# Two-layer hybrid of state-space scan and stick-breaking attention with paged cache

A Trainium2 kernel in Tile, and a series of changes to it. Each change is traced through the code, then its result is given.

The kernel runs two layers over 592 tokens, with the residual stream in eight [128, 592] SBUF tiles. `gemm` loads weights by DMA into `raw` tiles, `split` makes high and low float32r parts on ScalarE and VectorE, and `mm3` accumulates three products per k-tile into a pair of PSUM banks. Norm factors are computed by generators in `self.flows`, which `step` advances once per `mm3` matmul; while `self.hold` is true, finished pairs wait in `wait_done`. `pair_blocks` turns scores into weights with two Sigmoid activations, a reversed scan in `stay` and a multiply. The scheduler derives semaphores from tile accesses, gives a tile its slot at its first write and takes the slot back after the last access.

## The inputs

The reference program's inputs, by name, type and shape:

~~~text
x_prompt: float32 [1, 512, 1024]
x_sample: float32 [8, 8, 1024]
cache_k: float32 [2, 160, 128, 8, 64]
cache_v: float32 [2, 160, 128, 8, 64]
state_ssm: float32 [2, 8, 8, 64, 64]
state_conv: float32 [2, 8, 3, 768]
page_table: int32 [8, 16]
meta_tokens: float32 [16, 1024]
norm_ffn1: float32 [2, 1024]
ffn1_w_gu: float32 [2, 1024, 5632]
ffn1_w_down: float32 [2, 2816, 1024]
norm_mix: float32 [2, 1024]
w_in: float32 [2, 1024, 2824]
conv_w: float32 [2, 4, 768]
conv_b: float32 [2, 768]
dt_bias: float32 [2, 8]
A_log: float32 [2, 8]
D_skip: float32 [2, 8]
ssd_norm: float32 [2, 512]
q_norm: float32 [2, 64]
k_norm: float32 [2, 64]
sb_bias: float32 [2, 8]
sb_out_norm: float32 [2, 512]
w_out: float32 [2, 1024, 1024]
norm_ffn2: float32 [2, 1024]
ffn2_w_gu: float32 [2, 1024, 5632]
ffn2_w_down: float32 [2, 2816, 1024]
~~~

## The kernel

This version passes the check below. Parts that the changes do not touch are left out, as marked.

~~~python
from contextlib import ExitStack, contextmanager, nullcontext
import numpy as np
import concourse.bass as bass
import concourse.tile as tile
from concourse import mybir
F32 = mybir.dt.float32
F32R = mybir.dt.float32r
BF16 = mybir.dt.bfloat16
I32 = mybir.dt.int32
AF = mybir.ActivationFunctionType
ALU = mybir.AluOpType
PSUM = bass.MemoryType.PSUM
DRAM = bass.MemoryType.DRAM
D = 1024
KD = 8
DFF = 2816
NTOK = 592
NPHYS = 160
BIG = -30000.0
FAR = -1e20
CHUNKS = [(0, 16), (16, 128), (144, 128), (272, 128), (400, 128), (528, 64)]
def const_arrays():
# ... lines 23 to 27 left out
    c["ones"] = np.ones((128, 1))
    c["half"] = p[:, None] // 64 == np.arange(32)[None, :]
    o8 = np.zeros((128, 64))
    q64 = np.arange(64)
    same = q64[:, None] // 8 == q64[None, :] // 8
    o8[:64] = same
    c["one8"] = o8
    c["srep"] = p[:, None] % 32 == p[None, :] % 32
    a16 = np.arange(16)[None, :]
    c["sel16"] = (p[:, None] % 8 == a16 % 8) & (p[:, None] // 32 % 2 == a16 // 8)
    c["mko"] = ((p[:, None] // 8) % 4 == np.arange(4)[None, :])
    sm = np.zeros((128, 8))
    sm[:64] = q64[:, None] // 8 == np.arange(8)[None, :]
    c["seqm"] = sm
    dsel = np.zeros((128, 8))
    for h in range(8):
        dsel[h, h] = 1.0
        dsel[32 + h, h] = 1.0
    c["dsel"] = dsel
    c["koff"] = ((p % 8) * 16)[:, None]
    c["voff"] = ((p % 32) * 4)[:, None]
    c["mg"] = p[:, None] // 8 == a16
    c["mx"] = p[:, None] // 32 == np.arange(4)[None, :]
    c["kt16"] = np.broadcast_to(np.arange(16)[None, :], (128, 16))
    return {k: np.ascontiguousarray(v.reshape(128, -1)).astype(f) for k, v in c.items()}
def mask_arrays():
    p = np.arange(128)
    q64 = np.arange(64)
    same = q64[:, None] // 8 == q64[None, :] // 8
    m = {}
    m["id"] = np.eye(128)
    m["ns"] = np.where(p[None, :] < p[:, None], 0.0, FAR)
    m["nd"] = np.where(p[:, None] <= p[None, :], 0.0, BIG)
    r = p[:, None] % 32
    m["n4"] = np.where(np.arange(32)[None, :] < r, 0.0, BIG)
    n8s = np.zeros((128, 64))
    n8d = np.zeros((128, 64))
    n8s[:64] = np.where(same & (q64[None, :] < q64[:, None]), 0.0, BIG)
    n8s[64:] = n8s[:64]
    n8d[:64] = np.where(same & (q64[:, None] <= q64[None, :]), 0.0, BIG)
    m["n8s"] = n8s
    m["n8d"] = n8d
    m["tri"] = p[:, None] <= p[None, :]
    t8 = np.zeros((128, 64))
    t8[:64] = same & (q64[:, None] <= q64[None, :])
    m["tri8"] = t8
    return {k: v.astype(np.float32) for k, v in m.items()}
def pack(d):
    off, o = {}, 0
    for k, v in d.items():
        off[k] = (o, v.shape[1])
        o += v.shape[1]
    return off, np.ascontiguousarray(np.concatenate(list(d.values()), 1))
ORDER = "dts conv k z scan kfin vout P0-8 P8-10 P10-12 mix newk tail kout xload".split()
PRI = {"gemm": 508, "scan": 0, "kfin": 1140, "newk": 2458, "dts": 0, "gemm:k": 0, "gemm:conv": 199, "gemm:wo": 693, "tail": 799, "gemm:z": 1391}
UNIT = {
# ... lines 84 to 90 left out
class Kern:
    def __init__(self, tc, ctx, I, O, CA, CM):
        self.tc, self.nc, self.I, self.O = tc, tc.nc, I, O
        self.CA, self.CM = CA, CM
        pool = lambda name, bufs, **kw: ctx.enter_context(tc.tile_pool(name=name, bufs=bufs, **kw))
# ... lines 96 to 109 left out
    def cst(self, shape, name, dt=F32):
        return self.cp.tile(shape, dt, name=name)
    def act(self, name, shape=None, dt=F32):
        return self.ap.tile(shape or [128, NTOK], dt, name=name, tag="a")
    def tmp(self, name, shape=None, dt=F32):
        return self.tp.tile(shape or [128, 620], dt, name=name, tag="t")
    XTAGS = ["dec", "dec", "hx", "hx", "e2", "xd", "xe", "yt"]
    def hidden(self, name):
        self.nh = (getattr(self, "nh", 0) + 1) % 16
        if self.nh < 2:
            return self.kv.tile([128, NTOK], F32R, name=name, tag="kn", bufs=6)
        return self.ap.tile([128, NTOK], F32R, name=name, tag="a")
    def ssd(self, name, shape, tag=None):
        tag = tag or name
        return self.xp.tile(shape, F32, name=name, tag=tag, bufs=self.XTAGS.count(tag))
    def xtiles(self):
        self.X = [self.xp.tile([128, NTOK], F32, name=f"x{k}", tag=t, bufs=self.XTAGS.count(t))
                  for k, t in enumerate(self.XTAGS)]
    def half(self, name, dt=F32R, shape=None):
        return self.hp_.tile(shape or [128, NTOK], dt, name=name, tag="xh")
    def small(self, name, shape, dt=F32, bufs=None):
        return self.sm.tile(shape, dt, name=name, tag=name, bufs=bufs)
    WIDE, NARROW, PAST = ("g", "pm", "g", "pm", "g", "sc"), ("g",), ("sc", "pw", "po")
    def bank(self, name, shape=None, cycle=None):
        cycle = cycle or self.cycle
        self.turn += 1
        tag = cycle[self.turn % len(cycle)]
        pool = {"g": self.pg, "pm": self.pm}.get(tag, self.pq)
        return pool.tile(shape or [128, 512], F32, name=name, tag=tag)
    def pair(self, name, cycle=None):
        return [self.bank(f"{name}{h}", None, cycle) for h in range(2)]
    def own(self, tag, shape):
        return self.pq.tile(shape, F32, name=tag, tag=tag)
    def mis(self, shape, name="mis"):
        return self.pm.tile(shape, F32, name=name, tag="pm")
    @contextmanager
    def together(self, after=()):
# ... lines 147 to 163 left out
        for w in dict.fromkeys(need):
            self.tc.add_manual_dep(first, w, sync, reason="together")
        for i in self.after:
            self.tc.add_manual_dep(first, i.name, order, reason="together")
        for x, y in zip(g, g[1:]):
            self.tc.add_manual_dep(y, x.name, order, reason="together")
    def mm(self, *a, **k):
        if not self.grp:
            i = self.nc.tensor.matmul(*a, **k).ins
        else:
            with self.tc.high_priority(100000):
                i = self.nc.tensor.matmul(*a, **k).ins
        if self.grp is not None:
            self.grp.append(i)
        return i
    def cols(self, c0, n):
        self.c0, self.n = c0, n
        self.c1 = c0 + 2 * n
    def hv(self, t):
        return t[:, self.c0:self.c1].rearrange("p (a n) -> p a n", a=2)
    def each(self, ps, t):
        tv = self.hv(t)
        return [(ps[h][:, 0:self.n], tv[:, h, :]) for h in range(2)]
    def times_r(self, ps, t, P=128):
        tv, rv = self.hv(t), self.hv(self.R)
        for h in range(2):
            self.nc.vector.tensor_tensor(tv[0:P, h, :], ps[h][0:P, 0:self.n], rv[0:P, h, :], ALU.mult)
    def setup(self):
# ... lines 192 to 210 left out
        self.norm_end()
    def params(self, r0, names):
        nc, I = self.nc, self.I
        pr = self.tmp("prow")
# ... lines 215 to 230 left out
    def setup_rest(self):
# ... lines 232 to 256 left out
        self.hp = self.cst([128, 48], "hp")
        for i, nm in enumerate(("dt_bias", "A_log", "sb_bias")):
            nc.sync.dma_start(self.hp[:, i * 16:(i + 1) * 16],
                              I[nm].rearrange("l h -> (l h)").partition_broadcast(128))
        self.nA = self.cst([128, 16], "nA")
        nc.scalar.activation(self.nA, self.hp[:, 16:32], AF.Exp)
        nc.vector.tensor_scalar(self.nA, self.nA, -1.0, None, ALU.mult)
        self.nb = self.cst([128, 16], "nb")
        nc.vector.tensor_scalar(self.nb, self.hp[:, 32:48], -1.0, None, ALU.mult)
        self.b8 = self.cst([128, 16], "b8")
        nc.vector.tensor_scalar(self.b8, self.hp[:, 32:48], 8.0, None, ALU.mult)
        self.bq = self.cst([128, 8], "bq")
        for h in range(4):
            v = self.hp[32 * h:32 * h + 32, 32:48].rearrange("p (x h) -> p x h", h=4)[:, :, h]
            nc.vector.tensor_copy(self.bq[32 * h:32 * h + 32, 0:4], v)
            nc.vector.tensor_scalar(self.bq[32 * h:32 * h + 32, 4:8], v, -1.0, None, ALU.mult)
        self.bt4 = self.cst([128, 8], "bt4")
        for m in range(4):
            v = self.hp[32 * m:32 * m + 32, 32:48].rearrange("p (l m h) -> p l m h", l=2, h=2)[:, :, m, :]
            o = self.bt4[32 * m:32 * m + 32, :].rearrange("p (s l h) -> p s l h", s=2, l=2)
            nc.vector.tensor_copy(o[:, 0], v)
            nc.vector.tensor_scalar(o[:, 1], v, -1.0, None, ALU.mult)
        pti = self.tmp("pti", [128, 128], I32)
        nc.sync.dma_start(pti, I["page_table"].rearrange("b g -> (b g)").partition_broadcast(128))
        ptf, sel = self.tmp("ptf", [128, 128]), self.tmp("sel", [128, 128])
        nc.vector.tensor_copy(ptf, pti)
        kf = self.cst([128, 8], "kf")
        vf = self.cst([128, 32], "vf")
        for out, m in ((kf, self.c_mg), (vf, self.c_mx)):
            n, k = out.shape[1], m.shape[1]
            sv = sel.rearrange("p (a g) -> p a g", g=k)
            nc.vector.tensor_tensor(sv, ptf.rearrange("p (a g) -> p a g", g=k),
                                    m.unsqueeze(1).to_broadcast([128, n, k]), ALU.mult)
            while k > 1:
                k //= 2
                d = out.unsqueeze(2) if k == 1 else sv[:, :, 0:k]
                nc.vector.tensor_tensor(d, sv[:, :, 0:k], sv[:, :, k:2 * k], ALU.add)
        nc.vector.tensor_scalar(kf, kf, 128.0, self.c_koff, ALU.mult, ALU.add)
        nc.vector.tensor_scalar(vf, vf, 128.0, self.c_voff, ALU.mult, ALU.add)
        nc.vector.tensor_scalar(kf, kf, 0.5, None, ALU.mult)
        nc.vector.tensor_scalar(vf, vf, 0.5, None, ALU.mult)
        self.kidx, self.vidx = [], []
        for l in range(2):
            ki = self.cst([128, 8, 8], f"ki{l}", I32)
            nc.vector.scalar_tensor_tensor(ki, kf.unsqueeze(2).to_broadcast([128, 8, 8]), float(l * NPHYS * 64),
                                           self.c_kt16[:, 0:8].unsqueeze(1).to_broadcast([128, 8, 8]),
                                           ALU.add, ALU.add)
            vi = self.cst([128, 32, 2], f"vi{l}", I32)
            nc.vector.scalar_tensor_tensor(vi, vf.unsqueeze(2).to_broadcast([128, 32, 2]), float(l * NPHYS * 64),
                                           self.c_kt16[:, 0:2].unsqueeze(1).to_broadcast([128, 32, 2]),
                                           ALU.add, ALU.add)
            self.kidx.append(ki)
            self.vidx.append(vi)
        self.kflat = I["cache_k"].rearrange("l n (x k) h d -> (l n x) (k h d)", k=2)
        self.vflat = I["cache_v"].rearrange("l n (x k) h d -> (l n x) (k h d)", k=2)
        self.QBD = [self.cst([128, 16, 4, 8], f"qbd{i}") for i in range(1)]
        for t in self.QBD:
            nc.gpsimd.memset(t, 0.0)
        self.Cbd = [self.cst([128, 2, 128], f"cbd{i}") for i in range(1)]
        for t in self.Cbd:
# ... lines 317 to 326 left out
    def pcl(self, nm, l, k):
        c, per = self.pcol[nm]
        c += l * per + k
        return self.par[:, c:c + 1]
    def load_x(self):
# ... lines 332 to 338 left out
        toks = [(self.kv.tile([128, 1024], F32, name="xt", tag="kn", bufs=6), n, c) for _, n, c in src]
# ... lines 340 to 355 left out
    def store_y(self, h):
        nc = self.nc
        for b in range(5):
# ... lines 359 to 370 left out
            nc.sync.dma_start(dst[:, h * 512:(h + 1) * 512], y[0:n, :])
    def split_f(self, src, k):
        nc = self.nc
        a, b = self.c0, self.c1
        self.XH[k], self.XL[k] = self.half("mh"), self.half("ml")
        nc.scalar.activation(self.XH[k][:, a:b], src[:, a:b], AF.Copy)
        nc.vector.tensor_tensor(self.XL[k][:, a:b], src[:, a:b], self.XH[k][:, a:b].bitcast(F32), ALU.subtract)
    def norm_tile(self, k, nm, l, eng=None, sqeng=None):
# ... lines 379 to 382 left out
        self.XH[k], self.XL[k] = self.half("xh"), self.half("xl")
        nc.scalar.activation(self.XH[k][:, a:b], x[:, a:b], AF.Copy, scale=gain)
        nc.vector.scalar_tensor_tensor(self.XL[k][:, a:b], x[:, a:b], gain, self.XH[k][:, a:b].bitcast(F32),
                                       ALU.mult, ALU.subtract)
        sq = self.tmp("sq")
        if sqeng:
            sqeng.tensor_tensor(sq[:, a:b], x[:, a:b], x[:, a:b], ALU.mult)
        else:
            nc.scalar.activation(sq[:, a:b], x[:, a:b], AF.Square)
        if k == 0:
            self.acc = sq
        elif k == KD - 1:
            self.sq = sq
        else:
            (eng or nc.vector).tensor_tensor(self.acc[:, a:b], self.acc[:, a:b], sq[:, a:b], ALU.add)
    def groups(self):
        return [self.c0 + 128 * i for i in range(4)] + [self.c1 - 128]
    def sums(self, A, B, x, w, t, sel):
        n = self.c1 - self.c0 - 512
        for p, c, m in ((A, self.c0, 512), (B, self.c0 + 512, n)):
            self.nc.tensor.matmul(p[w * x:w * x + w, 0:m], sel, t[:, c:c + m], start=True, stop=True)
            yield
    def token_sums(self, out, squares, sel):
        for i, t0 in enumerate(self.groups()):
            for x, t in enumerate(squares):
                self.nc.tensor.matmul(out[:, i], t[:, t0:t0 + 128], sel, start=(x == 0), stop=(x == len(squares) - 1))
                yield
    def by_token(self, A, B, wait):
        nc = self.nc
        n = self.c1 - self.c0
        s = self.tmp("sums")
        nc.scalar.activation(s[:, 0:512], A, AF.Copy)
        nc.scalar.activation(s[:, 512:n], B[:, 0:n - 512], AF.Copy)
        for _ in range(wait):
            yield
        for i in range(4):
            nc.tensor.transpose(A[:, 128 * i:128 * i + 128], s[:, 128 * i:128 * i + 128], self.ident)
            yield
        nc.tensor.transpose(B, s[:, n - 128:n], self.ident)
        yield
    def tok(self, nm, dt=F32, n=8, bufs=1):
        return self.small(nm, [128, 5, 8], dt, bufs)[:, :, 0:n]
    def gather_sums(self, A, B, n, w):
        nc = self.nc
        v = self.tok("rg", n=n)
        pA, pB = A.rearrange("p (g c) -> p g c", c=128), B.unsqueeze(1)
        for p, o in ((pA, v[:, 0:4]), (pB, v[:, 4:5])):
            if w:
                u = p[:, :, ::w]
                k = 128 // w
                s = self.tok("rs", n=4)[:, 0:p.shape[1]]
                nc.vector.tensor_copy(s[:, :, 0:k], u)
                while k > n:
                    k //= 2
                    d = o if k == n else s[:, :, 0:k]
                    nc.vector.tensor_tensor(d, s[:, :, 0:2 * k:2], s[:, :, 1:2 * k:2], ALU.add)
            else:
                nc.vector.tensor_copy(o.rearrange("p g (m u) -> p g m u", u=2),
                                      p.rearrange("p g (m c) -> p g m c", c=32)[:, :, :, 0:2])
        return v
    def rsqrt(self, v, n, inv):
        nc = self.nc
        y, w, hi, lo = self.tok("ry", n=n), self.tok("rw", n=n), self.tok("rhi", F32R, n), self.tok("rlo", F32R, n)
        s, v = v, self.tok("rv", n=n)
        nc.vector.tensor_scalar(v, s, inv, 1e-6, ALU.mult, ALU.add)
        nc.vector.tensor_scalar(y.bitcast(I32), v.bitcast(I32), -0.5, float(0x5f3759df), ALU.mult, ALU.add)
        for _ in range(3):
            nc.vector.tensor_tensor(w, y, y, ALU.mult)
            nc.vector.scalar_tensor_tensor(w, w, -0.5, v, ALU.mult, ALU.mult)
            nc.vector.scalar_tensor_tensor(y, w, 1.5, y, ALU.add, ALU.mult)
        nc.vector.tensor_copy(hi, y)
        nc.vector.tensor_tensor(lo, y, hi.bitcast(F32), ALU.subtract)
        return y, (hi, lo, y)
    def spread(self, out, r, i, j, w):
        n = 128 // w
        parts, one = (r[0:2], self.identr) if w == 1 else (r[2:3], self.ident)
        for x, part in enumerate(parts):
            for u in range(w):
                self.mm(out[n * u:n * u + n], part[:, i, j + u:j + u + 1].to_broadcast([128, n]), one,
                        start=(x == 0), stop=(x == len(parts) - 1), skip_group_check=True)
            yield
    def spread_all(self, r, j, w, A, B):
        for i in range(4):
            yield from self.spread(A[:, 128 * i:128 * i + 128], r, i, j, w)
        yield from self.spread(B, r, 4, j, w)
    def both(self, A, B, t):
        a, b = self.c0, self.c1
        return [(A, t[:, a:a + 512]), (B[:, 128 - (b - a - 512):128], t[:, a + 512:b])]
    def factor(self, squares, inv, wait):
        nc = self.nc
        R = self.R = self.cp.tile([128, NTOK], F32, name="R", tag="R")
        rt = self.rt = self.small("rt", [128, 5, 1], bufs=1)
        def flow():
            for _ in range(wait[0]):
                yield
            A, B = self.own("po", [128, 512]), self.own("pw", [128, 128])
            P = B[:, 0:5].unsqueeze(2)
            yield from self.token_sums(P, squares, self.c_ones)
            y, r = self.rsqrt(P, 1, inv)
            nc.vector.tensor_copy(rt, y)
            for _ in range(wait[2]):
                yield
            yield from self.spread_all(r, 0, 1, A, B)
            for p, o in self.both(A, B, R):
                nc.scalar.activation(o, p, AF.Copy)
            self.hold = False
        self.hold = True
        self.flows.append(flow())
    def norm_end(self):
        self.factor([self.acc, self.sq], 1.0 / D, (8, 0, 20))
        self.acc = self.sq = None
    def raw(self, src, r0, nk, c0, ncol):
        t = self.wp.tile([128, 4, 256], F32, name="raw", tag="raw", bufs=3)
        self.nc.sync.dma_start(t[:, 0:nk, 0:ncol],
                               src[r0:r0 + nk * 128, c0:c0 + ncol].rearrange("(k p) c -> p k c", p=128))
        return t
    def split(self, t, nk, j):
        nc = self.nc
        hi = self.wp.tile([128, 4, 128], F32R, name="whi", tag="whi", bufs=3)
        lo = self.wp.tile([128, 4, 128], F32R, name="wlo", tag="wlo", bufs=3)
        s = t[:, 0:nk, j * 128:(j + 1) * 128]
        nc.scalar.activation(hi[:, 0:nk], s, AF.Copy)
        nc.vector.tensor_tensor(lo[:, 0:nk], s, hi[:, 0:nk].bitcast(F32), ALU.subtract)
        return hi, lo
    def mm3(self, ps, hi, lo, nk, XH, XL, first, last):
        nc = self.nc
        for h in range(2):
            for k in range(nk):
                for i, (w, x) in enumerate(((hi, XH[k]), (hi, XL[k]), (lo, XH[k]))):
                    nc.tensor.matmul(ps[h][:, 0:self.n], w[:, k, :], self.hv(x)[:, h, :],
                                     start=(first and k == 0 and i == 0),
                                     stop=(last and k == nk - 1 and i == 2))
                    self.step()
    def step(self):
        for f in list(self.flows):
            if next(f, self) is self:
                self.flows.remove(f)
    def drain(self):
        while self.flows:
            self.step()
    def ahead(self, what=None, unit=None):
        if not self.p0:
            return nullcontext()
        now = self.tc.cur_priority - self.p0
        u = UNIT.get(f"{what or self.gn}{unit}") if unit is not None else None
        if u is not None:
            return self.tc.high_priority(now - u)
        if what and unit is not None:
            return nullcontext()
        d = PRI.get(what) if what else PRI.get("gemm:" + self.gn, PRI["gemm"])
        return nullcontext() if d is None else self.tc.high_priority(max(0, now - d))
    def gemm(self, src, r0, nk, c0, XH, XL, done, wide=2):
        kcs = []
        k = 0
        while k < nk:
            n = min(4, nk - k)
            kcs.append((k, n))
            k += n
        raws = {}
        if self.gn != self.gl:
            self.gl, self.gi = self.gn, 0
        base = self.gi
        self.gi += wide
        def part(k, n, m, ps):
            if k not in raws:
                raws[k] = self.raw0 or self.raw(src, r0 + k * 128, n, c0, wide * 128)
                self.raw0 = None
            with self.ahead(None, base + m):
                hi, lo = self.split0 or self.split(raws[k], n, m)
                self.split0 = None
            self.mm3(ps, hi, lo, n, XH[k:], XL[k:], k == 0, k + n == nk)
        wait = self.wait_done
        for m in range(wide):
            ps = self.pair("g")
            for k, n in kcs:
                part(k, n, m, ps)
            wait.append((done, m, ps))
            if not self.hold:
                with self.ahead(None, base + m):
                    for f, i, p in wait:
                        f(i, p)
                wait.clear()
    def ffn(self, wgu, wdn, after, between=None):
        nc = self.nc
        a, b = self.c0, self.c1
        R = self.R
        XH, XL = list(self.XH), list(self.XL)
        for j0, nj in ((0, 8), (8, 8), (16, 6)):
            HH, HL, gs = [], [], []
            def gate(m, ps):
                g = self.tmp("gs")
                self.times_r(ps, g)
                nc.scalar.activation(g[:, a:b], g[:, a:b], AF.Silu)
                gs.append(g)
            def up(m, ps):
                u = self.tmp("us")
                self.times_r(ps, u)
                nc.vector.tensor_tensor(u[:, a:b], u[:, a:b], gs.pop(0)[:, a:b], ALU.mult)
                hh, hl = self.hidden("hh"), self.hidden("hl")
                nc.scalar.activation(hh[:, a:b], u[:, a:b], AF.Copy)
                nc.vector.tensor_tensor(hl[:, a:b], u[:, a:b], hh[:, a:b].bitcast(F32), ALU.subtract)
                HH.append(hh)
                HL.append(hl)
# ... lines 586 to 590 left out
                def down(mi, ps):
                    x = self.X[2 * mp + mi]
                    for p, v in self.each(ps, x):
                        nc.vector.scalar_tensor_tensor(v, p, 0.5, v, ALU.mult, ALU.add)
                    if j0 == 16:
                        after(2 * mp + mi)
# ... lines 597 to 599 left out
    def mixer(self, l):
        nc, I, O = self.nc, self.I, self.O
        win = I["w_in"][l]
        R = self.R
        XH, XL = list(self.XH), list(self.XL)
        spill = self.dr.tile([KD, 128, NTOK], F32, name=f"spill{l}")
# ... lines 606 to 608 left out
        S = {}
# ... lines 610 to 616 left out
        OT = q
        c0 = self.c0, self.n
        c1 = (16, 288) if l == 1 else c0
        def heads_k():
            S["k"] = self.heads(win, 1800, "k")
        def gate():
            self.cols(*c1)
            self.gate_in(win)
            self.cols(*c0)
        def mix():
            self.cols(*c1)
            self.gates()
            self.mix_ssd()
            self.cols(*c0)
        def xload():
            self.xtiles()
            for k in range(KD):
                nc.sync.dma_start(self.X[k], spill[k])
# ... lines 635 to 649 left out
        def odone(m, ps):
            x = self.X[m]
            for p, v in self.each(ps, x):
                nc.vector.tensor_tensor(v, p, v, ALU.add)
        MH, ML = list(self.XH), list(self.XL)
# ... lines 655 to 662 left out
        self.cycle = self.WIDE
        self.mix_sb(OT)
        MH, ML = list(self.XH), list(self.XL)
        def last(m, ps):
            t = self.tmp("ot")
            self.times_r(ps, t)
            x = self.X[m]
            a, b = self.c0, self.c1
            nc.vector.tensor_tensor(x[:, a:b], x[:, a:b], t[:, a:b], ALU.add)
            self.norm_tile(m, "norm_ffn2", l, nc.gpsimd)
        for mp in range(4):
            self.gemm(wo, 512, 4, mp * 256, MH[4:], ML[4:], lambda m, ps, mp=mp: last(2 * mp + m, ps))
        self.norm_end()
    def queries(self, win):
        nc, l = self.nc, self.l
        q = []
        g = self.pcl("q_norm", l, 0)
        A, B = self.own("sc", [128, 512]), self.own("pw", [128, 512])
        wait = (0, 16, 20)
        def flow(m, s):
            for _ in range(wait[0]):
                yield
            P = A[:, 0:40].rearrange("p (g h) -> p g h", g=5)
            yield from self.token_sums(P[:, :, 2 * m:2 * m + 2], [s], self.c_half[:, 0:2])
            if m < 3:
                return
            rt2, v = self.tok("rt2", n=1), self.tok("rq")
            nc.vector.tensor_tensor(rt2, self.rt, self.rt, ALU.mult)
            nc.vector.tensor_tensor(v, P, rt2.to_broadcast([128, 5, 8]), ALU.mult)
            y, r = self.rsqrt(v, 8, 1.0 / 64)
            self.r8, self.nr8 = (self.small(n, [128, 5, 8], bufs=1) for n in ("r8", "nr8"))
            for _ in range(wait[2]):
                yield
            hb = B.rearrange("p (m t) -> p m t", m=4)
            for i in range(4):
                yield from self.spread(hb[:, i], r, 4, 2 * i, 2)
            nc.vector.tensor_scalar(self.r8, y, 0.125, None, ALU.mult)
            nc.vector.tensor_scalar(self.nr8, y, -0.125, None, ALU.mult)
            self.qs, self.qt = self.small("qs", [128, 4, 64], bufs=1), self.small("qt", [128, 4, 32], bufs=1)
            for i in range(4):
                nc.vector.tensor_tensor(self.qs[:, i], q[i][:, 528:592], hb[:, i, 64:128], ALU.mult)
            qd = self.dr.tile([128, 256], F32, name=f"qd{l}")
            nc.sync.dma_start(qd, self.qs.rearrange("p m t -> p (m t)"))
            self.rep = self.cp.tile([128, 4, 4, 64], F32, name="rep", tag="rep")
            for a in range(4):
                nc.sync.dma_start(self.rep[32 * a:32 * a + 32].rearrange("p b m t -> p b (m t)"),
                                  qd.rearrange("(b p) x -> p b x", p=32))
            for i in range(4):
                nc.vector.tensor_tensor(self.qt[:, i], q[i][:, 496:528], hb[:, i, 32:64], ALU.mult)
        def done(m, ps):
            t, s = self.act("q"), self.tmp("hsq")
            for (p, v), (_, w), h in zip(self.each(ps, t), self.each(ps, s), range(2)):
                nc.scalar.activation(w, p, AF.Square)
                nc.vector.scalar_tensor_tensor(v, p, g, self.hv(self.R)[:, h, :], ALU.mult, ALU.mult)
            q.append(t)
            self.flows.append(flow(len(q) - 1, s))
# ... lines 719 to 721 left out
    def heads(self, win, c0, nm):
        T = []
        def done(m, ps):
            t = self.act(nm)
            self.times_r(ps, t)
            T.append(t)
        for p in range(2):
            self.gemm(win, 0, 8, c0 + p * 256, self.XH, self.XL, done)
        return T
    def head_norm(self, T, gain, cycle):
        nc = self.nc
        A, B = self.bank("ss", None, cycle), self.bank("ss", None, cycle)
# ... lines 734 to 742 left out
        B = self.bank("hb", [128, 4, 128], cycle)
        for m in range(4):
            A = self.bank("hb", None, cycle)
# ... lines 746 to 749 left out
    def tok_major(self, tiles, c, n, out):
        nc = self.nc
        ps = self.bank("tm")
        for m in range(4):
            nc.tensor.transpose(ps[0:n, m * 128:(m + 1) * 128], tiles[m][:, c:c + n], self.ident)
        nc.scalar.activation(out[0:n, :], ps[0:n, :], AF.Copy)
    def kv_dst(self, nm, b):
        if b < 5:
            n = 128 if b < 4 else 16
            return self.O[nm + "_prompt"][self.l, 0, b * 128:b * 128 + n].rearrange("t h d -> t (h d)"), b * 128, n
        return self.O[nm + "_sample"][self.l].rearrange("b t h d -> (b t) (h d)"), 528, 64
    def k_out(self, k):
        for b in range(6):
            dst, c, n = self.kv_dst("k", b)
            t = self.tmp("ko", [128, 512])
            self.tok_major(k, c, n, t)
            self.nc.sync.dma_start(dst, t[0:n, :])
    def values(self, win):
        nc, l = self.nc, self.l
        ps = [self.bank("v") for _ in range(5)]
        for kp in range(4):
            t = self.wp.tile([128, 4, 256], F32, name="raw", tag="raw", bufs=3)
# ... lines 772 to 781 left out
        self.vd = self.dr.tile([NTOK, 512], F32, name=f"vd{l}")
# ... lines 783 to 793 left out
    def v_out(self):
        self.V = []
        for b in range(6):
            _, t0, n = self.kv_dst("v", b)
            t = self.half("vk", F32, [128, 512])
            self.nc.sync.dma_start(t[0:n, :], self.vd[t0:t0 + n])
            self.V.append(t)
    def conv(self, win):
# ... lines 802 to 812 left out
        self.XC = []
        def done(m, ps):
            j = len(self.XC)
            u = self.tmp("u")
# ... lines 817 to 907 left out
    def chunk(self, c, t0, L, hT):
        nc, l, I, O = self.nc, self.l, self.I, self.O
        XC = self.XC
# ... lines 911 to 1047 left out
    def normed(self, tiles, groups, gains, inv, k0):
# ... lines 1049 to 1051 left out
        A, B = self.mis([128, 512], "gs"), self.mis([128, 128], "gs")
# ... lines 1053 to 1059 left out
        for g, grp in enumerate(groups):
            A, B = self.mis([128, 512], "gb"), self.mis([128, 128], "gb")
# ... lines 1062 to 1067 left out
    def gate_in(self, win):
        nc = self.nc
        a, b = self.c0, self.c1
        self.zd = self.dr.tile([4, 128, NTOK], F32, name=f"zd{self.l}")
        n = [0]
        def done(m, ps):
            z, s = self.tmp("zi"), self.tmp("zsg")
            self.times_r(ps, z)
            nc.scalar.activation(s[:, a:b], z[:, a:b], AF.Sigmoid)
            nc.vector.tensor_tensor(z[:, a:b], z[:, a:b], s[:, a:b], ALU.mult)
            nc.sync.dma_start(self.zd[n[0]][:, a:b], z[:, a:b])
            n[0] += 1
        for p in range(2):
            self.gemm(win, 0, 8, p * 256, self.XH, self.XL, done)
    def gates(self):
        nc = self.nc
        a, b = self.c0, self.c1
        for m in range(4):
            y = self.XC[m]
            z = self.tmp("z", [128, NTOK])
            nc.sync.dma_start(z[:, a:b], self.zd[m][:, a:b])
            nc.vector.tensor_tensor(y[:, a:b], y[:, a:b], z[:, a:b], ALU.mult)
    def mix_ssd(self):
        self.normed(self.XC, [(0, 1), (2, 3)], lambda m: self.pcl("ssd_norm", self.l, m), 1.0 / 256, 0)
    def mix_sb(self, OT):
        nc = self.nc
        a, b, n = self.c0, self.c1, self.n
        sq = []
        for m, t in enumerate(OT):
            gain = self.pcl("sb_out_norm", self.l, m)
            self.XH[4 + m], self.XL[4 + m] = self.half("mh"), self.half("ml")
            nc.scalar.activation(self.XH[4 + m][:, a:b], t[:, a:b], AF.Copy, scale=gain)
            nc.vector.scalar_tensor_tensor(self.XL[4 + m][:, a:b], t[:, a:b], gain, self.XH[4 + m][:, a:b].bitcast(F32),
                                           ALU.mult, ALU.subtract)
            s = self.tmp("gsq")
            nc.scalar.activation(s[:, a:b], t[:, a:b], AF.Square)
            sq.append(s)
        self.factor(sq, 1.0 / 512, (0, 8, 20))
    def sigmoids(self, be, st, z, bias, nbias):
        nc = self.nc
        nc.scalar.activation(be, z, AF.Sigmoid, scale=0.125, bias=bias)
        nc.scalar.activation(st, z, AF.Sigmoid, scale=-0.125, bias=nbias)
    def stay(self, st, rows, a, b):
        sv = st[0:rows, a + 1:b][:, ::-1]
        self.nc.vector.tensor_tensor_scan(sv, sv, self.zero[0:rows].to_broadcast([rows, b - a - 1]), 1.0, ALU.mult, ALU.add)
    def prompt_attn(self, q, k, OT, i0, i1):
        for i in range(i0, i1):
            with self.ahead("prompt", i):
                rest = self.pair_blocks(q, k, OT, i // 3, ((3,), (2, 0), (1,))[i % 3], i)
            if i > i0:
                with self.ahead("prompt", i - 1):
                    todo()
            todo = rest
        with self.ahead("prompt", i1 - 1):
            todo()
    def pair_blocks(self, q, k, OT, m, blocks, i):
# ... lines 1124 to 1131 left out
        far = [nc.tensor.matmul(z[hp][:, s0 + n - 128:s0 + n], self.m_id, self.m_ns, start=(s0 == 0), stop=False,
                                skip_group_check=True).ins for b, s0, n in seg for hp in range(2)]
        with self.together(far):
            for b, s0, n in seg:
                for hp in range(2):
                    r0 = 64 * hp
                    self.mm(z[hp][:, s0:s0 + n], q[m][r0:r0 + 64, 128 * b:128 * b + 128], k[m][r0:r0 + 64, 0:n],
                            start=False, stop=(b == seg[-1][0]), skip_group_check=True)
        be = []
        for hp in range(2):
            e, s = (self.half(x, F32, [128, 512]) for x in ("be", "st"))
            be.append(e)
            c = 8 * l + 2 * m + hp
            for b, s0, n in seg:
                h = 2 * m + hp
                zv = z[hp][:, s0:s0 + n]
                nc.scalar.activation(e[:, s0:s0 + n], zv, AF.Sigmoid, scale=self.r8[:, b, h:h + 1], bias=self.hp[:, 32 + c:33 + c])
                nc.scalar.activation(s[:, s0:s0 + n], zv, AF.Sigmoid, scale=self.nr8[:, b, h:h + 1], bias=self.nb[:, c:c + 1])
                self.stay(s, 128, s0, s0 + n)
            nc.vector.tensor_tensor(e[:, 0:o - 1], e[:, 0:o - 1], s[:, 1:o], ALU.mult)
        def rest():
            wt = []
            for hp in range(2):
                p = new("zt")
                for kb in range(o // 128):
                    nc.tensor.transpose(p[:, kb * 128:(kb + 1) * 128], be[hp][:, kb * 128:(kb + 1) * 128], self.ident)
                w = self.kv.tile([128, 512], F32, name="wp", tag="wp", bufs=2)
                nc.scalar.activation(w[:, 0:o], p[:, 0:o], AF.Copy)
                wt.append(w)
            p = new("zo")
            with self.together():
                for b, s0, n in seg:
                    for kb in range(b + 1):
                        for hp in range(2):
                            h = 2 * m + hp
                            self.mm(p[64 * hp:64 * hp + 64, 128 * b:128 * b + 128], V[kb][:, h * 64:(h + 1) * 64],
                                    wt[hp][:, s0 + kb * 128:s0 + kb * 128 + 128], start=(kb == 0), stop=(kb == b))
            at = slice(blocks[-1], blocks[0] + 1, 2)
            d, s = (x[:, 0:512].rearrange("p (b t) -> p b t", b=4)[:, at] for x in (OT[m], p))
            nc.vector.tensor_copy(d, s)
        return rest
    def prompt_tail(self, q, k):
        nc, l, V = self.nc, self.l, self.V
        self.tail = self.small("tail", [128, 4, 16], bufs=1)
        for hp in range(2):
# ... lines 1177 to 1195 left out
            wt = self.kv.tile([128, 512], F32, name="wp", tag="wp", bufs=2)
# ... lines 1197 to 1211 left out
    def new_keys(self, q, k):
# ... lines 1213 to 1249 left out
        wt = self.kv.tile([128, 512], F32, name="wp", tag="wp", bufs=2)
# ... lines 1251 to 1258 left out
    def past(self):
        self.oP = self.cp.tile([128, 4, 64], F32, name="oP", tag="oP")
# ... lines 1261 to 1271 left out
    def past_scores(self, s):
# ... lines 1273 to 1277 left out
        be = [self.kv.tile([128, 512], F32, name="pbe", tag="pb", bufs=4) for _ in range(2)]
        st = [self.kv.tile([128, 512], F32, name="pst", tag="pb", bufs=4) for _ in range(2)]
        for half in range(2):
            sc = self.own("sc", [128, 2, 256])
            for tb in range(2):
                kns, kts = [], []
                for u in range(2):
                    kn = self.kv.tile([128, 1024], F32, name="kn", tag="kn", bufs=6)
# ... lines 1286 to 1289 left out
                for quad in range(2):
                    kt = self.kv.tile([128, 4, 8, 32], F32, name="kt", tag="kt")
# ... lines 1292 to 1308 left out
    def past_weights(self, s, be, st):
# ... lines 1310 to 1325 left out
        for quad in range(2):
# ... lines 1327 to 1332 left out
            wt = self.kv.tile([128, 4, 16, 8], F32, name="wt", tag="wt")
# ... lines 1334 to 1337 left out
    def past_values(self, s, wts):
        nc, l = self.nc, self.l
        po = self.own("po", [128, 512])
        for e in range(2):
            for a2 in range(2):
                vs = []
                for a in (2 * a2, 2 * a2 + 1):
                    v = self.kv.tile([128, 2, 512], F32, name="v", tag="kn", bufs=6)
# ... lines 1346 to 1365 left out
    def run(self):
        I = self.I
# ... lines 1368 to 1378 left out
_INS = ["x_prompt", "x_sample", "cache_k", "cache_v", "state_ssm", "state_conv", "page_table", "meta_tokens",
# ... lines 1380 to 1382 left out
_OUTS = [("y_prompt", (1, 512, 1024)), ("y_sample", (8, 8, 1024)), ("k_prompt", (2, 1, 528, 8, 64)),
# ... lines 1384 to 1386 left out
def build(nc, inputs):
    arrays, I, O = {}, {}, {}
    CA, CM = pack(const_arrays()), pack(mask_arrays())
    given = {k: np.ascontiguousarray(inputs[k]) for k in _INS}
    given["c_const"], given["c_mask"] = CA[1], CM[1]
    for name, a in given.items():
        arrays["in_" + name] = a
        I[name] = nc.dram_tensor("in_" + name, a.shape, mybir.dt.from_np(a.dtype), kind="ExternalInput").ap()
    for name, shape in _OUTS:
        O[name] = nc.dram_tensor("out_" + name, shape, F32, kind="ExternalOutput").ap()
# ... lines 1397 to 1400 left out
def kernel(**inputs):
    import concourse.bacc as bacc
    from concourse.bass_utils import run_bass_kernel_spmd
    nc = bacc.Bacc("TRN2", target_bir_lowering=False, num_devices=1)
    arrays = build(nc, inputs)
    r = run_bass_kernel_spmd(nc, [arrays], core_ids=[0])
    return tuple(r.results[0]["out_" + name] for name, _ in _OUTS)
~~~

## The check

Each version is built for the chip and then run in the instruction-level simulator with its race detector on. The run must end, and the outputs must be finite and agree with the reference within bounds. A version can fail by a data race (a PSUM bank conflict among them), a semaphore race, a deadlock, NaN or inf, wrong values, a read of memory that it has not written, or a refusal by the build. The simulator fills memory that was never written with NaN and refuses most reads of bytes that still belong to an earlier tile. Tile gives a tile its slot at its first write; tiles of one tag take their slots in the order in which the code first writes them, while other ready work may be reordered; a deadlock over slots is found when the kernel is built.

## Change 1, to the kernel above

~~~diff
--- before.py
+++ after.py
@@ -46,8 +46,6 @@
     c["dsel"] = dsel
     c["koff"] = ((p % 8) * 16)[:, None]
     c["voff"] = ((p % 32) * 4)[:, None]
-    c["mg"] = p[:, None] // 8 == a16
-    c["mx"] = p[:, None] // 32 == np.arange(4)[None, :]
     c["kt16"] = np.broadcast_to(np.arange(16)[None, :], (128, 16))
     return {k: np.ascontiguousarray(v.reshape(128, -1)).astype(f) for k, v in c.items()}
 def mask_arrays():
@@ -276,21 +274,18 @@
             o = self.bt4[32 * m:32 * m + 32, :].rearrange("p (s l h) -> p s l h", s=2, l=2)
             nc.vector.tensor_copy(o[:, 0], v)
             nc.vector.tensor_scalar(o[:, 1], v, -1.0, None, ALU.mult)
-        pti = self.tmp("pti", [128, 128], I32)
-        nc.sync.dma_start(pti, I["page_table"].rearrange("b g -> (b g)").partition_broadcast(128))
-        ptf, sel = self.tmp("ptf", [128, 128]), self.tmp("sel", [128, 128])
-        nc.vector.tensor_copy(ptf, pti)
+        ptk = self.cst([128, 8], "ptk", I32)
+        ptv = self.cst([128, 32], "ptv", I32)
+        pt = I["page_table"]
+        for g in range(16):
+            nc.sync.dma_start(ptk[8 * g:8 * g + 8, :], pt[:, g].partition_broadcast(8))
+        ptr = pt.rearrange("b (a x) -> x (b a)", x=4)
+        for x in range(4):
+            nc.sync.dma_start(ptv[32 * x:32 * x + 32, :], ptr[x].partition_broadcast(32))
         kf = self.cst([128, 8], "kf")
         vf = self.cst([128, 32], "vf")
-        for out, m in ((kf, self.c_mg), (vf, self.c_mx)):
-            n, k = out.shape[1], m.shape[1]
-            sv = sel.rearrange("p (a g) -> p a g", g=k)
-            nc.vector.tensor_tensor(sv, ptf.rearrange("p (a g) -> p a g", g=k),
-                                    m.unsqueeze(1).to_broadcast([128, n, k]), ALU.mult)
-            while k > 1:
-                k //= 2
-                d = out.unsqueeze(2) if k == 1 else sv[:, :, 0:k]
-                nc.vector.tensor_tensor(d, sv[:, :, 0:k], sv[:, :, k:2 * k], ALU.add)
+        nc.vector.tensor_copy(kf, ptk)
+        nc.vector.tensor_copy(vf, ptv)
         nc.vector.tensor_scalar(kf, kf, 128.0, self.c_koff, ALU.mult, ALU.add)
         nc.vector.tensor_scalar(vf, vf, 128.0, self.c_voff, ALU.mult, ALU.add)
         nc.vector.tensor_scalar(kf, kf, 0.5, None, ALU.mult)
@@ -1148,7 +1143,7 @@
                 nc.scalar.activation(e[:, s0:s0 + n], zv, AF.Sigmoid, scale=self.r8[:, b, h:h + 1], bias=self.hp[:, 32 + c:33 + c])
                 nc.scalar.activation(s[:, s0:s0 + n], zv, AF.Sigmoid, scale=self.nr8[:, b, h:h + 1], bias=self.nb[:, c:c + 1])
                 self.stay(s, 128, s0, s0 + n)
-            nc.vector.tensor_tensor(e[:, 0:o - 1], e[:, 0:o - 1], s[:, 1:o], ALU.mult)
+            nc.gpsimd.tensor_tensor(e[:, 0:o - 1], e[:, 0:o - 1], s[:, 1:o], ALU.mult)
         def rest():
             wt = []
             for hp in range(2):
~~~

The change loads the page-table entries for `kf` and `vf` by small broadcast DMAs into `ptk` and `ptv` instead of masking a full copy, and moves the multiply of `e` by `s` in `pair_blocks` to GpSimd. Two things are to be checked: whether `ptk` and `ptv` hold in every partition the entries the masks selected, and whether the GpSimd multiply touches only SBUF operands after `stay` has finished.

`mg` was true where `p // 8` equals g, so `kf[p, b]` was entry (b, p // 8). The new loop writes the eight entries `pt[:, g]` to partitions `8 * g:8 * g + 8`, and sixteen DMAs cover all 128. `mx` gave `vf[p, a]` the flat entry 4a + p // 32. Position 4b + a of `ptr[x]` is flat entry 16b + 4a + x, which is 4(4b + a) + x, and it goes to partitions `32 * x:32 * x + 32`. Both tiles hold the old selection. Each `tensor_copy` depends on all DMAs into its source, and `pack` recomputes the offsets after `mg` and `mx` go.

`e` and `s` come from `self.half`, and `be[hp]` later feeds a PE transpose as an input. PE cannot read PSUM, so these tiles are in SBUF and not in PSUM, which GpSimd cannot access. The PSUM tile `z` is read by ScalarE alone. `stay` writes `s` for each segment on VectorE, and the multiply that reads `s[:, 1:o]` is traced after it, so a tracked dependency orders the two. It writes `e` at the columns it reads, and `s` is a separate tile.

Verdict: it passes the check.

Result: the version passed the check.

## Change 2, on top of change 1

~~~diff
--- before.py
+++ after.py
@@ -397,11 +397,6 @@
         for p, c, m in ((A, self.c0, 512), (B, self.c0 + 512, n)):
             self.nc.tensor.matmul(p[w * x:w * x + w, 0:m], sel, t[:, c:c + m], start=True, stop=True)
             yield
-    def token_sums(self, out, squares, sel):
-        for i, t0 in enumerate(self.groups()):
-            for x, t in enumerate(squares):
-                self.nc.tensor.matmul(out[:, i], t[:, t0:t0 + 128], sel, start=(x == 0), stop=(x == len(squares) - 1))
-                yield
     def by_token(self, A, B, wait):
         nc = self.nc
         n = self.c1 - self.c0
@@ -419,7 +414,7 @@
         return self.small(nm, [128, 5, 8], dt, bufs)[:, :, 0:n]
     def gather_sums(self, A, B, n, w):
         nc = self.nc
-        v = self.tok("rg", n=n)
+        v = self.tok("rv", n=n)
         pA, pB = A.rearrange("p (g c) -> p g c", c=128), B.unsqueeze(1)
         for p, o in ((pA, v[:, 0:4]), (pB, v[:, 4:5])):
             if w:
@@ -438,8 +433,7 @@
     def rsqrt(self, v, n, inv):
         nc = self.nc
         y, w, hi, lo = self.tok("ry", n=n), self.tok("rw", n=n), self.tok("rhi", F32R, n), self.tok("rlo", F32R, n)
-        s, v = v, self.tok("rv", n=n)
-        nc.vector.tensor_scalar(v, s, inv, 1e-6, ALU.mult, ALU.add)
+        nc.vector.tensor_scalar(v, v, inv, 1e-6, ALU.mult, ALU.add)
         nc.vector.tensor_scalar(y.bitcast(I32), v.bitcast(I32), -0.5, float(0x5f3759df), ALU.mult, ALU.add)
         for _ in range(3):
             nc.vector.tensor_tensor(w, y, y, ALU.mult)
@@ -471,9 +465,11 @@
             for _ in range(wait[0]):
                 yield
             A, B = self.own("po", [128, 512]), self.own("pw", [128, 128])
-            P = B[:, 0:5].unsqueeze(2)
-            yield from self.token_sums(P, squares, self.c_ones)
-            y, r = self.rsqrt(P, 1, inv)
+            w = 128 // len(squares)
+            for x, s in enumerate(squares):
+                yield from self.sums(A, B, x, w, s, self.c_ones.to_broadcast([128, w]))
+            yield from self.by_token(A, B, wait[1])
+            y, r = self.rsqrt(self.gather_sums(A, B, 1, w), 1, inv)
             nc.vector.tensor_copy(rt, y)
             for _ in range(wait[2]):
                 yield
@@ -677,13 +673,14 @@
         def flow(m, s):
             for _ in range(wait[0]):
                 yield
-            P = A[:, 0:40].rearrange("p (g h) -> p g h", g=5)
-            yield from self.token_sums(P[:, :, 2 * m:2 * m + 2], [s], self.c_half[:, 0:2])
+            yield from self.sums(A, B, m, 32, s, self.c_half)
             if m < 3:
                 return
-            rt2, v = self.tok("rt2", n=1), self.tok("rq")
+            yield from self.by_token(A, B[:, 0:128], wait[1])
+            v = self.gather_sums(A, B[:, 0:128], 8, 0)
+            rt2 = self.tok("rt2", n=1)
             nc.vector.tensor_tensor(rt2, self.rt, self.rt, ALU.mult)
-            nc.vector.tensor_tensor(v, P, rt2.to_broadcast([128, 5, 8]), ALU.mult)
+            nc.vector.tensor_tensor(v, v, rt2.to_broadcast([128, 5, 8]), ALU.mult)
             y, r = self.rsqrt(v, 8, 1.0 / 64)
             self.r8, self.nr8 = (self.small(n, [128, 5, 8], bufs=1) for n in ("r8", "nr8"))
             for _ in range(wait[2]):
~~~

The change replaces `token_sums` in `factor` and `queries` by `sums`, `by_token` and `gather_sums`, tags the gathered result `rv`, and lets `rsqrt` scale its argument in place. Two things are to be checked: whether all rows and columns of `A` and `B` that `by_token` copies have been written by `sums`, and whether at most one `rv` tile is needed at any time through `gather_sums` and `rsqrt`.

`norm_end` passes two tiles, so w = 64; `mix_sb` passes four, so w = 32; the query flows use 32 with the 32-column `c_half`. `sums` writes rows `w * x:w * x + w`, which gives all 128 rows. It fills 512 columns of `A` and `c1 - c0 - 512` of `B`. `by_token` copies `A` whole and `B[:, 0:n - 512]` with n = `c1 - c0`, the same columns, and its transposes read `s` only below n. In `queries`, `step` advances flows in list order, so flows 0 to 2 have traced both matmuls before the third turn of flow 3 starts the copies. Everything copied has been written.

`tok` gives `rv` one slot, which `gather_sums` takes. `factor` passes the result straight to `rsqrt`; `queries` first multiplies it in place by `rt2`. `nc.vector.tensor_scalar(v, v, inv, 1e-6, ALU.mult, ALU.add)` asks for no further slot. The last read of `v` is in the third iteration, and only `y`, `hi` and `lo` are returned. In both flows no `yield` stands between `gather_sums` and the end of `rsqrt`, so another flow cannot ask for a second `rv` in between.

Verdict: it passes the check.

Result: the version passed the check.

## Change 3, on top of change 2

~~~diff
--- before.py
+++ after.py
@@ -433,7 +433,8 @@
     def rsqrt(self, v, n, inv):
         nc = self.nc
         y, w, hi, lo = self.tok("ry", n=n), self.tok("rw", n=n), self.tok("rhi", F32R, n), self.tok("rlo", F32R, n)
-        nc.vector.tensor_scalar(v, v, inv, 1e-6, ALU.mult, ALU.add)
+        s, v = v, self.tok("rv", n=n)
+        nc.vector.tensor_scalar(v, s, inv, 1e-6, ALU.mult, ALU.add)
         nc.vector.tensor_scalar(y.bitcast(I32), v.bitcast(I32), -0.5, float(0x5f3759df), ALU.mult, ALU.add)
         for _ in range(3):
             nc.vector.tensor_tensor(w, y, y, ALU.mult)
~~~

The change makes `rsqrt` write its scaled input into a new tile of tag `rv` instead of overwriting its argument. Two things are to be checked: whether the one `rv` slot can be given to the new tile while `s`, as returned by `gather_sums`, is still to be read, and whether the seed and the three iterations all read the scaled `v`.

`tok` has `bufs=1`, so tag `rv` owns one slot. In the version it starts from, `gather_sums` already makes its result with `self.tok("rv", n=n)`, and `factor` calls `self.rsqrt(self.gather_sums(A, B, 1, w), 1, inv)`. The add into `o` is that tile's first write and takes the slot: one of one held. Inside `rsqrt` this tile becomes `s`, and the new `v` carries the same tag.

The new tile is first written by `nc.vector.tensor_scalar(v, s, inv, 1e-6, ALU.mult, ALU.add)`, which is also the last read of `s`. The instruction needs a free `rv` slot; the slot is held by `s`; `s` gives it back only after this instruction has read it. Neither can go first, and the first `norm_end`, called in `setup`, already meets this.

The seed and the three iterations do name the rebound `v`, so the arithmetic would be right, but they never issue. `hi` and `lo` are never made, `spread_all` cannot fill `R`, and `times_r` cannot empty its PSUM pairs. The build ends in a deadlock on `rv`.

Verdict: it deadlocks.

Result: the version deadlocked.

~~~text
DeadlockException: Deadlock detected!
Tile h0_8910 (needed by I-8911, InstDMACopy from kernel.py::1018) is waiting for a slot of tag 'hx' of pool 'xp' (bufs=2); all of that tag's slots are held by x2_106, x3_107.
Tile rv_317 (needed by I-318, InstTensorScalarPtr from kernel.py::437) is waiting for a slot of tag 'rv' (without tag= or offset=, a tile's tag is its name) of pool 'sm' (bufs=1); all of that tag's slots are held by rv_306.
Tile raw_742 (needed by I-743, InstDMACopy from kernel.py::488) is waiting for a slot of tag 'raw' (without tag= or offset=, a tile's tag is its name) of pool 'wp' (bufs=3); all of that tag's slots are held by raw_584, raw_614, raw_712.
Tile g0_516 (needed by I-522, InstMatmult from kernel.py::504) is waiting for a slot of tag 'sc' of pool 'pq' (bufs=1); all of that tag's slots are held by g0_272.
[cut]
~~~

## Change 4, to the kernel above

~~~diff
--- before.py
+++ after.py
@@ -504,14 +504,17 @@
         nc.scalar.activation(hi[:, 0:nk], s, AF.Copy)
         nc.vector.tensor_tensor(lo[:, 0:nk], s, hi[:, 0:nk].bitcast(F32), ALU.subtract)
         return hi, lo
-    def mm3(self, ps, hi, lo, nk, XH, XL, first, last):
+    def mm3(self, ps, hi, lo, nk, XH, XL, first, last, after=None):
         nc = self.nc
         for h in range(2):
             for k in range(nk):
                 for i, (w, x) in enumerate(((hi, XH[k]), (hi, XL[k]), (lo, XH[k]))):
-                    nc.tensor.matmul(ps[h][:, 0:self.n], w[:, k, :], self.hv(x)[:, h, :],
-                                     start=(first and k == 0 and i == 0),
-                                     stop=(last and k == nk - 1 and i == 2))
+                    mm = nc.tensor.matmul(ps[h][:, 0:self.n], w[:, k, :], self.hv(x)[:, h, :],
+                                          start=(first and k == 0 and i == 0),
+                                          stop=(last and k == nk - 1 and i == 2)).ins
+                    if after:
+                        self.tc.add_manual_dep(mm, after.name, mybir.DependencyInfo(
+                            mybir.DependencyClass.NoSync, mybir.DependencyReason.DATA), reason="behind")
                     self.step()
     def step(self):
         for f in list(self.flows):
@@ -531,7 +534,7 @@
             return nullcontext()
         d = PRI.get(what) if what else PRI.get("gemm:" + self.gn, PRI["gemm"])
         return nullcontext() if d is None else self.tc.high_priority(max(0, now - d))
-    def gemm(self, src, r0, nk, c0, XH, XL, done, wide=2):
+    def gemm(self, src, r0, nk, c0, XH, XL, done, wide=2, after=None):
         kcs = []
         k = 0
         while k < nk:
@@ -550,7 +553,7 @@
             with self.ahead(None, base + m):
                 hi, lo = self.split0 or self.split(raws[k], n, m)
                 self.split0 = None
-            self.mm3(ps, hi, lo, n, XH[k:], XL[k:], k == 0, k + n == nk)
+            self.mm3(ps, hi, lo, n, XH[k:], XL[k:], k == 0, k + n == nk, after)
         wait = self.wait_done
         for m in range(wide):
             ps = self.pair("g")
@@ -1099,10 +1102,14 @@
             nc.scalar.activation(self.XH[4 + m][:, a:b], t[:, a:b], AF.Copy, scale=gain)
             nc.vector.scalar_tensor_tensor(self.XL[4 + m][:, a:b], t[:, a:b], gain, self.XH[4 + m][:, a:b].bitcast(F32),
                                            ALU.mult, ALU.subtract)
+        for m, t in enumerate(OT):
             s = self.tmp("gsq")
             nc.scalar.activation(s[:, a:b], t[:, a:b], AF.Square)
-            sq.append(s)
-        self.factor(sq, 1.0 / 512, (0, 8, 20))
+            if m % 2:
+                nc.vector.tensor_tensor(sq[-1][:, a:b], sq[-1][:, a:b], s[:, a:b], ALU.add)
+            else:
+                sq.append(s)
+        self.factor(sq, 1.0 / 512, (8, 2, 20))
     def sigmoids(self, be, st, z, bias, nbias):
         nc = self.nc
         nc.scalar.activation(be, z, AF.Sigmoid, scale=0.125, bias=bias)
~~~

The change adds an optional, default-off ordering argument `after` to `mm3` and `gemm`, and makes `mix_sb` square in a second loop, add squares in pairs, and pass two tiles to `factor` with new waits. Two things are to be checked: whether the two tiles in `sq` hold all four squares when `token_sums` reads them, and whether the held `gemm` results keep enough PSUM banks until the flow writes `R`.

In the second loop m = 0 and m = 2 append their `gsq` tile; m = 1 and m = 3 add theirs into `sq[-1]`. The list is therefore s0 + s1 and s2 + s3, over columns `a:b`. `factor` receives it after the loop, so each matmul in `token_sums` is traced after the VectorE adds and waits for them as a read after a write. The two tiles are summed with `start` at x = 0 and `stop` at x = 1, so all four squares enter every token's sum.

`after` defaults to None and no printed call of `gemm` passes it, so no edge is added. `factor` uses `wait[0]` and `wait[2]` only. The old flow yielded 0 + 20 + 20 + 10 = 50 times; the new one yields 8 + 10 + 20 + 10 = 48. `hold` clears on step 51 before and step 49 now. Each `mm3` of `gemm(wo, 512, 4, ...)` makes 2 × 4 × 3 = 24 steps, so both fall in the third pair, steps 49 to 72. Three pairs, six banks, are held either way: one pass of the six-entry `WIDE` cycle, beside `po` and `pw`.

Verdict: it passes the check.

Result: the version passed the check.

## Change 5, to the kernel above

~~~diff
--- before.py
+++ after.py
@@ -443,8 +443,7 @@
     def rsqrt(self, v, n, inv):
         nc = self.nc
         y, w, hi, lo = self.tok("ry", n=n), self.tok("rw", n=n), self.tok("rhi", F32R, n), self.tok("rlo", F32R, n)
-        s, v = v, self.tok("rv", n=n)
-        nc.vector.tensor_scalar(v, s, inv, 1e-6, ALU.mult, ALU.add)
+        nc.vector.tensor_scalar(v, v, inv, 1e-6, ALU.mult, ALU.add)
         nc.vector.tensor_scalar(y.bitcast(I32), v.bitcast(I32), -0.5, float(0x5f3759df), ALU.mult, ALU.add)
         for _ in range(3):
             nc.vector.tensor_tensor(w, y, y, ALU.mult)
@@ -682,13 +681,14 @@
         def flow(m, s):
             for _ in range(wait[0]):
                 yield
-            P = A[:, 0:40].rearrange("p (g h) -> p g h", g=5)
-            yield from self.token_sums(P[:, :, 2 * m:2 * m + 2], [s], self.c_half[:, 0:2])
+            yield from self.sums(A, B, m, 32, s, self.c_half)
             if m < 3:
                 return
-            rt2, v = self.tok("rt2", n=1), self.tok("rq")
+            yield from self.by_token(A, B[:, 0:128], wait[1])
+            v = self.gather_sums(A, B[:, 0:128], 8, 0)
+            rt2 = self.tok("rt2", n=1)
             nc.vector.tensor_tensor(rt2, self.rt, self.rt, ALU.mult)
-            nc.vector.tensor_tensor(v, P, rt2.to_broadcast([128, 5, 8]), ALU.mult)
+            nc.vector.tensor_tensor(v, v, rt2.to_broadcast([128, 5, 8]), ALU.mult)
             y, r = self.rsqrt(v, 8, 1.0 / 64)
             self.r8, self.nr8 = (self.small(n, [128, 5, 8], bufs=1) for n in ("r8", "nr8"))
             for _ in range(wait[2]):
~~~

The change makes `rsqrt` scale its argument in place and computes the query sums in `queries` by `sums`, `by_token` and `gather_sums`. Two things are to be checked: whether `P` in `factor`, a PSUM view of `B`, can be written and reread by `rsqrt` before `spread_all` overwrites `B`, and whether the four `sums` flows fill every part of `A` and `B` that `by_token` copies.

`P` is `B[:, 0:5].unsqueeze(2)`, fp32 in PSUM. The Trainium skill, page "PSUM — Partial Sum Buffer", lets VectorE write 4-byte dtypes there and take one tensor input from it. The in-place `tensor_scalar` and the seed have `v` as sole tensor input, and each iteration's `scalar_tensor_tensor(w, w, -0.5, v, ...)` pairs it with `w` from SBUF. `spread_all` overwrites `B` with matmuls that read `hi` and `lo`, which are made from `y` after the third iteration. That data order puts every reread of `P` before the overwrite.

Flow m calls `sums` with w = 32, so it writes rows `32 * m` to `32 * m + 31`; four flows give 128 rows. Columns are 512 of `A` and `c1 - c0 - 512` of `B`, exactly what `by_token` copies, and its last transpose reads `s[:, n - 128:n]`, all copied. `step` advances each listed flow once in order, so flows 0 to 2 have traced both matmuls before flow 3 reaches its copies. `gather_sums` then picks columns `32 * m` and `32 * m + 1`, the two heads that `c_half` summed.

Verdict: it passes the check.

Result: the version passed the check.

## Change 6, on top of change 5

~~~diff
--- before.py
+++ after.py
@@ -443,7 +443,8 @@
     def rsqrt(self, v, n, inv):
         nc = self.nc
         y, w, hi, lo = self.tok("ry", n=n), self.tok("rw", n=n), self.tok("rhi", F32R, n), self.tok("rlo", F32R, n)
-        nc.vector.tensor_scalar(v, v, inv, 1e-6, ALU.mult, ALU.add)
+        s, v = v, self.tok("rv", n=n)
+        nc.vector.tensor_scalar(v, s, inv, 1e-6, ALU.mult, ALU.add)
         nc.vector.tensor_scalar(y.bitcast(I32), v.bitcast(I32), -0.5, float(0x5f3759df), ALU.mult, ALU.add)
         for _ in range(3):
             nc.vector.tensor_tensor(w, y, y, ALU.mult)
~~~

The change makes `rsqrt` write its scaled input into a separate tile of tag `rv` instead of overwriting its argument. Two things are to be checked: whether the `rv` slot is free at that first write while `s`, from `gather_sums` or from `P` in `factor`, is still held, and whether the seed and all three iterations read the new `v`.

In the version it starts from, `gather_sums` allocates its result as `self.tok("rg", n=n)`, and `P` in `factor` is a PSUM view of the `pw` tile. With the change, `self.tok("rv", n=n)` stands in no printed line outside `rsqrt`. In both flows `s` therefore does not hold the one `rv` slot: it holds `rg` or a PSUM bank. The slot's previous holder can only be the `v` of an earlier `rsqrt` call. That call has no `yield`, so all its instructions are traced before the next call begins. It returns `y, (hi, lo, y)` and not `v`, whose last read is in its third iteration. None of those reads waits for the new write, so they finish and the slot comes back.

`s, v = v, self.tok("rv", n=n)` evaluates its right side first: `s` is the argument and `v` the new tile. `tensor_scalar(v, s, inv, 1e-6, ...)` fills it over the same n columns. The seed reads `v.bitcast(I32)`, and each of the three trips reads `v` in `scalar_tensor_tensor(w, w, -0.5, v, ...)`. No later line of `rsqrt` names `s`, so every step uses the scaled values.

Verdict: it passes the check.

Result: the version passed the check.
